# A change to a kernel

A Trainium2 kernel in raw Bass. Each change is traced through the code before it is run; then its result is given, and at the end why.

## The inputs

From the reference program:

~~~python
D_MODEL = 1024
BATCH = 1
SEQ = 256
DEPTH = 2
DA_HEADS = 4
DA_HEAD_DIM = 64
DA_WIDTH = DA_HEADS * 2 * DA_HEAD_DIM
CONV_CH = 512
CONV_WIDTH = 31
SB_HEADS = 8
SB_HEAD_DIM = 64
SB_WIDTH = SB_HEADS * SB_HEAD_DIM
N_BRANCH = 3
Q_BLOCK = 128
ROPE_THETA = 10000.0
MAX_POS_OFFSET = 1024
EPS = 1e-6
NEG_INF = -1e30
IN_SIZES = (DA_WIDTH, DA_WIDTH, DA_WIDTH, 2 * CONV_CH, SB_WIDTH, SB_WIDTH, SB_WIDTH, N_BRANCH * D_MODEL)
IN_COLS = sum(IN_SIZES)
IN_SPLITS = tuple(int(v) for v in np.cumsum(IN_SIZES)[:-1])
N_EXPERTS = 64
TOP_K = 8
N_GROUPS = 8
TOPK_GROUPS = 4
EXPERT_FF = 256
SHARED_FF = 256
ROUTED_SCALE = 2.5
EXPERT_BLOCK = 128
CTX_LEN = 256
GRID_W = 64
N_EVEN = (DEPTH + 1) // 2
N_ODD = DEPTH // 2
M_HEADS = 4
M_HEAD_DIM = D_MODEL // M_HEADS
M_WIDTH = M_HEADS * M_HEAD_DIM
M_CHUNK = 128
M_CONV = 3
P_WINDOWS = (2, 4, 8, 16)
P_GROUPS = len(P_WINDOWS)
P_GROUP_DIM = D_MODEL // P_GROUPS
P_WIDTH = P_GROUPS * P_GROUP_DIM
AB_WIDTH = M_WIDTH + P_WIDTH
def setup_inputs(seed=0):
    out = dict(first_inputs(seed))
    for name, value in second_inputs(seed + 1).items():
        if name != "x":
            out[name + "_2"] = value
    return out
def setup_inputs(seed=0):
    import zlib
    import numpy as np
    out = dict(_drawn_inputs(seed))
    spreads = {}
    factors = {'norm_mix_g': 4.078,
     'qn_g': 5.141,
     'kn_g': 6.735,
     'lam_q1': 4.167,
     'lam_k1': 6.063,
     'subln_g': 4.576,
     'b_dw': 5.315,
     'conv_ln_g': 6.273,
     'conv_ln_b': 8.0,
     'b_proj_b': 5.381,
     'g_pre_2': 3.778,
     'g_post_2': 7.163,
     'ab_mnorm_2': 22.421,
     'ab_pool_scale_2': 8.0,
     'c_sink_2': 64.0,
     'lam_q2': 2.858}
    for name, (base, spread) in spreads.items():
        noise = np.random.default_rng([zlib.crc32(name.encode()), seed]).standard_normal(out[name].shape)
        drawn = base * np.exp(spread * noise) if base else spread * noise
        out[name] = __import__('jax').numpy.asarray(drawn.astype(out[name].dtype))
    for name, factor in factors.items():
        out[name] = (out[name] * factor).astype(out[name].dtype)
    return out
~~~

## The kernel

This version passes the check below. Parts that the changes do not touch are left out, as marked.

~~~python
import math
from contextlib import ExitStack
import numpy as np
import concourse.bass as bass
from concourse import mybir
F32 = mybir.dt.float32
I32 = mybir.dt.int32
U32 = mybir.dt.uint32
ALU = mybir.AluOpType
ACT = mybir.ActivationFunctionType
AX = mybir.AxisListType.X
P = 128
# ... lines 13 to 34 left out
def make_consts():
# ... lines 36 to 63 left out
    before = np.where(p[:, None] < p[None, :], 0.0, NEG)
# ... lines 65 to 76 left out
    for i in range(2):
        q = i * P + p
        ok = np.abs(q[:, None] - t[None, :]) <= 128
        assert ok[:, i * P:(i + 1) * P].all()
# ... lines 81 to 93 left out
class Signal:
    def __init__(self, sem, name, table, ps):
        self.sem, self.name, self.table, self.ps, self.n = sem, name, table, ps, 0
# ... lines 97 to 107 left out
    def all(self):
        return self.sem, self.n
class Kit:
    def __init__(self, nc, ctx, I, consts, out):
        self.nc, self.ctx, self.I, self.consts, self.out = nc, ctx, I, consts, out
        self.te, self.ac, self.ve, self.gp, self.sp = nc.tensor, nc.scalar, nc.vector, nc.gpsimd, nc.sync
        self.ev, self.ps = {}, {}
        self.pe = Signal(self.sem("matmul_done"), "pe", self.ev, self.ps)
        self.act = Signal(self.sem("act_done"), "act", self.ev, self.ps)
        self.dve = Signal(self.sem("dve_done"), "dve", self.ev, self.ps)
# ... lines 118 to 151 left out
        if self.over or (self.need is not None and self.need not in K.ev):
# ... lines 153 to 159 left out
def run(K, programs, lasting=()):
# ... lines 161 to 181 left out
def meet(K, eng, own, name, wait=True):
    K.ev[("end", name, own.name)] = own.all()
# ... lines 184 to 193 left out
    def __init__(self, K, at=0):
        self.K, self.at = K, at
# ... lines 196 to 205 left out
def memory(K):
    nc, ctx = K.nc, K.ctx
    K.cst = K.sb("cst", [P, K.consts.shape[1]])
    K.ring_t = K.sb("ring", [P, UNITS * UNIT])
    K.xT = K.sb("xT", [P, 8, 512])
    K.hT = K.sb("hT", [P, 4096])
    K.par = K.sb("par", [P, 928])
    K.ar = K.sb("ar", [P, AR_COLS])
    K.banks = [ctx.enter_context(nc.psum_tensor(f"ps{i}", [P, 512], F32)) for i in range(8)]
    K.wdw = [K.sb(f"wdw{l}", [P, 124]) for l in range(LAYERS)]
    K.pmisc = K.sb("pmisc", [P, P])
    K.cosT, K.sinT = K.sb("cosT", [P, 256]), K.sb("sinT", [P, 256])
    K.landed = [K.sem(f"ring_landed{i}") for i in range(UNITS + 1)]
    K.mod_kept = [nc.dram_tensor(f"mod_kept{i}", (8, D), F32).ap() for i in range(4)]
    K.s_more = [[K.sem(f"more_landed{l}{i}") for i in range(2)] for l in range(LAYERS)]
    K.more = [[Signal(K.sem(f"more_{n}{l}"), n, K.ev, K.ps) for n in ("pe", "act", "dve")] for l in range(LAYERS)]
    K.h = K.hT[:, 0:2048].rearrange("p (k t) -> p k t", k=8)
    K.merged = K.hT[:, 2048:4096].rearrange("p (k t) -> p k t", k=8)
    K.ident, K.ones = C(K, "ident"), C(K, "ones")
# ... lines 225 to 230 left out
    K.craw = col(24).rearrange("p (c k) -> p c k", c=3)
    K.cact = col(24).rearrange("p (c k) -> p c k", c=3)
    K.bmod = [col(48).rearrange("p (j k) -> p j k", j=6) for _ in range(LAYERS)]
    K.bmod2 = [col(24).rearrange("p (j k) -> p j k", j=3) for _ in range(2)]
    K.gmix, K.gffn, K.gpre, K.gpost = [[col(8) for _ in range(2)] for _ in range(4)]
    K.brow = [col(64) for _ in range(LAYERS)]
    K.bgate, K.sink = col(4), col(16)
    K.mods = [col(48).rearrange("p (c j k) -> p c j k", c=1, j=6) for _ in range(LAYERS)]
    K.mods2 = [col(48).rearrange("p (c j k) -> p c j k", c=2, j=3) for _ in range(2)]
    K.neglam, K.sublnS = [[col(1) for _ in range(LAYERS)] for _ in range(2)]
    K.lams, K.lexp = col(4), col(4)
    K.amix, K.affn = [[col(8) for _ in range(LAYERS)] for _ in range(2)]
    K.sc2, K.gt2 = [[col(16).rearrange("p (s k) -> p s k", s=2) for _ in range(2)] for _ in range(2)]
    K.e_x, K.t_x = [[col(MORE) for _ in range(LAYERS)] for _ in range(2)]
    K.e_int = [col(MORE).bitcast(I32) for _ in range(LAYERS)]
    K.n_int = [col(1).bitcast(I32) for _ in range(LAYERS)]
# ... lines 247 to 253 left out
def ring_plan(K):
    I = K.I
    def cols(key, w, c0, n, units):
        src = w.rearrange("(p k) n -> p k n", k=8)[:, :, c0:c0 + n]
# ... lines 258 to 262 left out
        src = w.rearrange("(k p) n -> p k n", k=8)[:, 4 * q:4 * q + 4, :]
        K.plan(key, 2, [(lambda f: k_major(f, D, 4), src)])
    def rows(key, w, k, units):
        src = w.rearrange("(c p) n -> p c n", c=k)
# ... lines 267 to 278 left out
    def apart(l, e):
        up_at, down_at = None, None
        if e < 2:
            free = [("proj_ps", l, 2, 7), ("mod", *later_parts(l)[-1])]
# ... lines 283 to 290 left out
    def mod(name, l, j):
        for q in range(2):
            cols((name, l, j, q), I["w_mod" if name == "mod" else "w_mod_2"][l], j * D + q * 512, 512, 2)
    for j in (1, 0):
        mod("mod", 0, j)
    for l in range(LAYERS):
        if l == 1:
            mod(*early_parts(l)[0])
        for n, b in enumerate((1, 2, 0, 3)):
            for q in range(2):
                cols(("in", l, b, q), I["w_in"][l], b * D + q * 512, 512, 2)
            for key in early_parts(l)[n:n + 1] if l == 0 else ():
                mod(*key)
        gate(l, 0)
        for key in later_parts(l)[:BESIDE]:
            mod(*key)
        for b, n in enumerate(("w_proj_a", "w_proj_b", "w_proj_c")):
# ... lines 308 to 310 left out
            for key in later_parts(l)[BESIDE + b:BESIDE + b + 1]:
                mod(*key)
# ... lines 313 to 342 left out
    K.loads = []
# ... lines 344 to 351 left out
        K.flat[key] = K.ring_t[:, pos * UNIT:(pos + units) * UNIT]
        K.loads.append((key, [("used", *x[2]) for x in under], [(dst(K.flat[key]), src) for dst, src in parts]))
        pos += units
def sp_program(K):
# ... lines 356 to 358 left out
    sp.dma_start(K.bmod[0], K.I["b_mod"][0].rearrange("(j p k) -> p j k", j=6, k=8)).then_inc(K.s_part, 16)
# ... lines 360 to 367 left out
        for dst, src in parts:
# ... lines 369 to 380 left out
    K.rows, K.lamrow, K.posi = arena(3, P), arena(8, 64), arena(256)
    K.posf, K.ang, K.rn, K.wrap = [arena(256) for _ in range(4)]
    K.rt0 = arena(2, 1024)
    K.xin = K.hT[:, 0:2048].rearrange("p (i d) -> p i d", i=2)
    I = K.I
    K.misc, at = [], 0
    K.misc_rows = []
# ... lines 388 to 405 left out
    K.n_rows = at
    K.PM = {k: K.pmisc[:, o:o + n] for k, o, n in K.misc}
def act_params(K):
    ac, I = K.ac, K.I
# ... lines 410 to 413 left out
def pool_params(K):
    I = K.I
    K.gp.wait_ge(*(yield ("ring", "mod", 0, 1, 1)))
    def load(dst, src, slow=False):
        K.gp.dma_start(dst, src, allow_slow_non_contiguous=slow).then_inc(K.s_par, 16)
# ... lines 419 to 422 left out
    for dst, src in K.misc_rows:
# ... lines 424 to 427 left out
    for l in range(LAYERS):
        if l == 1:
            load(K.bmod[l], I["b_mod"][l].rearrange("(j p k) -> p j k", j=6, k=8))
# ... lines 431 to 445 left out
def pe_mod_rows(K, name, l, j, col, only=None):
# ... lines 447 to 460 left out
def pe_mod_first(K, j):
    te, rows = K.te, pe_mod_rows(K, "mod", 0, j, first_cond(K))
    while (yield from step(rows)):
        pass
    for n in range(2):
        b = yield from K.bank(("mod", "mod", 0, j))
        if n == 0:
            te.wait_ge(*(yield ("mod_row", "mod", 0, j, 1)))
        for k in range(4):
            ins = te.transpose(b[:, k * P:(k + 1) * P], K.rt0[:, j, (4 * n + k) * P:(4 * n + k + 1) * P], K.ident)
        ins.then_inc(*K.pe("mod_turned", j, n, ps=b))
def early_parts(l):
    return [("mod", 0, j) for j in range(2, 6)] if l == 0 else [("mod", 1, 5)]
def later_parts(l):
    if l == 0:
        return [("mod", 1, j) for j in range(5)]
# ... lines 477 to 490 left out
        K.ac.wait_ge(*(yield ("mod_ps", *parts[n], q)))
        if q == 0 and n >= 2:
            K.ac.wait_ge(*(yield ("mod_kept", *parts[n - 2])))
        K.ac.activation(K.rt1[n % 2][:, q * 512:(q + 1) * 512], K.ps[("mod_ps", *parts[n], q)][:, :],
                        ACT.Copy).then_inc(*K.act("mod_row", *parts[n], q))
        yield PAUSE
def pe_mod_later(K, l, n0, n1, bank=None):
    for name, q, j in later_parts(l)[n0:n1]:
        col = first_cond(K) if name == "mod" else (lambda kk: K.cact2[:, kk, :])
        yield from pe_mod_rows(K, name, q, j, col, only=bank)
def act_mod_later(K, l, n0, n1):
    first = len(early_parts(l))
    for n in range(n0, min(n1, len(later_parts(l)))):
        yield from act_mod_row(K, l, first + n)
def pool_mods(K, l, n0, n1):
    gp, parts = K.gp, early_parts(l) + later_parts(l)
    for n in range(n0, min(n1, len(parts))):
        key = parts[n]
        r = 4 if key[0] == "mod" else 8
        kept, col = K.mod_kept[n % 4], K.mcol[n]
        gp.wait_ge(*(yield ("mod_row", *key, 1)))
        if n >= 4:
            gp.wait_ge(*(yield ("mod_col", *parts[n - 4])))
        gp.dma_start(kept[0:r, :], K.rt1[n % 2][0::P // r, :]).then_inc(K.s_kept, 16)
        K.n_kept += 16
        K.ev["mod_kept", *key] = (K.s_kept, K.n_kept)
        gp.wait_ge(*K.ev["mod_kept", *key])
        gp.dma_start(col[:, 0:r, :], kept[0:r, :].rearrange("r (p k) -> p r k", k=8)).then_inc(K.s_col, 16)
        K.ev["mod_col", *key] = (K.s_col, K.n_kept)
def dve_mod_sum(K, dst, src, bias, key):
    ve = K.ve
    ve.tensor_reduce(dst, src, AX, ALU.add).then_inc(*K.dve())
    ve.wait_ge(*K.dve.all())
    ve.tensor_tensor(dst, dst, bias, ALU.add).then_inc(*K.dve(*key))
def dve_mod_part(K, l, key):
    name, q, j = key
    col = K.mcol[(early_parts(l) + later_parts(l)).index(key)]
    K.ve.wait_ge(*(yield ("mod_col", *key)))
    if name == "mod":
        dve_mod_sum(K, K.mods[q][:, 0, j, :], col[:, 0:4, :].rearrange("p t k -> p k t"), K.bmod[q][:, j, :], ("mod", *key))
        return
    for c in range(2):
        dve_mod_sum(K, K.mods2[q][:, c, j, :], col.rearrange("p (t c) k -> p c k t", c=2)[:, c], K.bmod2[q][:, j, :],
                    ("mod", *key) if c == 1 else ())
def pe_turn_in(K, src, c0):
    for i in range(2):
        for k0 in (0, 4):
            b = yield from K.bank(("xT0", c0, i, k0))
            for k in range(k0, k0 + 4):
                ins = K.te.transpose(b[:, (k - k0) * P:(k - k0 + 1) * P], src[:, i, k::8], K.ident)
            ins.then_inc(*K.pe("x_turned", c0, i, k0, ps=b))
def act_turned_in(K, c0):
    for i in range(2):
        for k0 in (0, 4):
            K.ac.wait_ge(*(yield ("x_turned", c0, i, k0)))
            K.ac.activation(K.xT[:, k0:k0 + 4, c0 + i * P:c0 + (i + 1) * P],
                            K.ps["x_turned", c0, i, k0][:, :].rearrange("p (k t) -> p k t", k=4),
                            ACT.Copy).then_inc(*K.act("xT0", c0, i, k0))
def act_mod_first(K, j):
    for q in range(2):
        K.ac.wait_ge(*(yield ("mod_ps", "mod", 0, j, q)))
        dst = K.rt0[:, j, :].rearrange("p (k f) -> p f k", k=8)[:, q * 64:(q + 1) * 64, :]
        K.ac.activation(dst, K.ps["mod_ps", "mod", 0, j, q][:, :].rearrange("p (f k) -> p f k", k=8),
                        ACT.Copy).then_inc(*K.act("mod_row", "mod", 0, j, q))
def pe_start(K):
    te = K.te
    te.wait_ge(K.s_first, 16)
    te.wait_ge(K.s_x, 16)
    yield from pe_turn_in(K, K.xin, 256)
    yield from pe_norm(K, ("mix", 0), 256, K.sq8)
    te.wait_ge(*(yield ("cact",)))
    yield from pe_mod_first(K, 1)
    yield from pe_mod_first(K, 0)
def act_start(K):
    ac = K.ac
    ac.wait_ge(K.s_c, 48)
    ac.activation(K.cact, K.craw, ACT.Silu).then_inc(*K.act("cact"))
    yield from act_turned_in(K, 256)
    ac.wait_ge(K.s_first, 16)
    yield from act_norm_sum(K, ("mix", 0), 256, 256, K.sq8, K.r1,
# ... lines 571 to 586 stand in the diff
    for l in range(LAYERS):
        b = yield from K.bank(("wdw", l))
        te.transpose(b[:, 0:124], K.rows[0:124, l, :],
                     K.ident[0:124, 0:124]).then_inc(*K.pe("wdw_turned", l, ps=b))
    b = yield from K.bank(("misc",))
    te.transpose(b[:, 0:K.n_rows], K.rows[0:K.n_rows, 2, :],
                 K.ident[0:K.n_rows, 0:K.n_rows]).then_inc(*K.pe("misc_turned", ps=b))
def act_tables(K):
    ac = K.ac
    ac.wait_ge(*(yield ("params",)))
    ac.wait_ge(*(yield ("misc",)))
    ac.wait_ge(*(yield ("sin_arg",)))
    ac.activation(K.sinT[:, :], K.ang, ACT.Sin).then_inc(*K.act("sin"))
    ac.wait_ge(*(yield ("cos_arg",)))
    ac.activation(K.cosT[:, :], K.rn, ACT.Sin).then_inc(*K.act("cos"))
    ac.wait_ge(*(yield ("lams",)))
    ac.activation(K.lexp, K.lams, ACT.Exp).then_inc(*K.act("lexp"))
def dve_tables(K):
    ve, own = K.ve, K.dve.all
    ve.wait_ge(*(yield ("params",)))
    for l in range(LAYERS):
        ve.wait_ge(*(yield ("wdw_turned", l)))
        ve.tensor_copy(K.wdw[l][:, :], K.ps["wdw_turned", l][:, 0:124]).then_inc(*K.dve("wdw", l))
    ve.wait_ge(*(yield ("misc_turned",)))
    ve.tensor_copy(K.pmisc[:, 0:K.n_rows], K.ps["misc_turned",][:, 0:K.n_rows]).then_inc(*K.dve("misc"))
    two_pi, magic, half = 2.0 * math.pi, 1.5 * 2.0 ** 23, 3.1415925
    c1, c2 = 6.28125, 0.00193500518798828125
    ang, rn = K.ang, K.rn
    ve.tensor_copy(K.posf, K.posi.bitcast(I32)).then_inc(*K.dve())
    ve.wait_ge(*own())
    ve.tensor_scalar(ang, K.posf, C(K, "inv"), None, ALU.mult).then_inc(*K.dve())
    ve.wait_ge(*own())
    ve.tensor_scalar(rn, ang, 1.0 / two_pi, magic, ALU.mult, ALU.add).then_inc(*K.dve())
    ve.wait_ge(*own())
    ve.tensor_scalar(rn, rn, magic, None, ALU.subtract).then_inc(*K.dve())
    for cc in (c1, c2, two_pi - c1 - c2):
        ve.wait_ge(*own())
        ve.scalar_tensor_tensor(ang, rn, -cc, ang, ALU.mult, ALU.add).then_inc(*K.dve())
    ve.wait_ge(*own())
    ve.tensor_scalar(ang, ang, half, -half, ALU.min, ALU.max).then_inc(*K.dve("sin_arg"))
    ve.wait_ge(*own())
    ve.tensor_scalar(rn, ang, math.pi / 2, None, ALU.add).then_inc(*K.dve())
    ve.wait_ge(*own())
    ve.tensor_scalar(K.wrap, rn, math.pi, -two_pi, ALU.is_gt, ALU.mult).then_inc(*K.dve())
    ve.wait_ge(*own())
    ve.tensor_tensor(rn, rn, K.wrap, ALU.add).then_inc(*K.dve())
    ve.wait_ge(*own())
    ve.tensor_scalar(rn, rn, half, -half, ALU.min, ALU.max).then_inc(*K.dve("cos_arg"))
    for l in range(LAYERS):
        for q in range(2):
            row = K.lamrow[:, 4 * l + 2 * q, :]
            ve.tensor_tensor(row, row, K.lamrow[:, 4 * l + 2 * q + 1, :], ALU.mult).then_inc(*K.dve())
            ve.wait_ge(*own())
            ve.tensor_reduce(K.lams[:, 2 * l + q:2 * l + q + 1], row, AX, ALU.add).then_inc(*K.dve())
    K.dve.also("lams")
    ve.wait_ge(*(yield ("lexp",)))
    for l in range(LAYERS):
        ve.tensor_tensor(K.neglam[l], K.lexp[:, 2 * l + 1:2 * l + 2], K.lexp[:, 2 * l:2 * l + 1],
                         ALU.subtract).then_inc(*K.dve())
        ve.wait_ge(*own())
        ve.tensor_scalar(K.neglam[l], K.neglam[l], -LAM_INIT[l], None, ALU.add).then_inc(*K.dve())
        ve.tensor_scalar(K.sublnS[l], K.PM["subln_g", l], 1.0 - LAM_INIT[l], None, ALU.mult).then_inc(*K.dve())
def act_norm_sum(K, tag, c0, n, sq, r, before, table=True):
    ac = K.ac
    if table:
        ac.preload_act_table_set(LN_EXP)
    for k in range(0, 8, 2):
        for key in before(k):
            ac.wait_ge(*(yield key))
        ac.activation(sq[:, k:k + 2, :], K.xT[:, k:k + 2, c0:c0 + n], ACT.Square).then_inc(*K.act("sq", tag, k))
    ac.wait_ge(*(yield ("norm_sum", tag)))
    ac.activation(r, K.ps["norm_sum", tag][:, 0:n], ACT.Ln, bias=C(K, "eps"), scale=1.0 / D).then_inc(*K.act())
    ac.wait_ge(*K.act.all())
    ac.activation(r, r, ACT.Exp, scale=-0.5).then_inc(*K.act("rstd", tag))
def act_norm_shift(K, tag, n, h, shift):
    for k in range(8):
        for s in range(n // 256):
            seg = slice(s * 256, (s + 1) * 256)
            K.ac.wait_ge(*(yield ("normed", tag, k, s)))
            K.ac.activation(h[:, k, seg], h[:, k, seg], ACT.Identity,
                            bias=shift[s][:, k:k + 1]).then_inc(*K.act("h", tag, k, s))
def act_norm(K, tag, c0, n, h, shift, sq, r, before, table=True):
# ... lines 669 to 678 left out
    ve = K.ve
# ... lines 680 to 685 left out
def dve_scale(K, dst, part, gain):
    K.ve.scalar_tensor_tensor(dst, part, 1.0, gain, ALU.add, ALU.mult).then_inc(*K.dve())
def layer_memory(K):
    arena = Arena(K)
    K.sq8, K.r1 = arena(8, 256), arena(256)
    arena = Arena(K)
    K.qR, K.kR = arena(4, 256), arena(4, 256)
    K.va, K.vc = arena(2, 512), arena(2, 512)
    K.hpad, K.acc = arena(4, 286), arena(4, 256)
    K.qc, K.kc = K.merged[:, 0:4, :], K.merged[:, 4:8, :]
    keep = arena.at
    K.q_raw, K.q_sq, K.q_t1, K.q_r = [[arena(2, 256) for _ in range(2)] for _ in range(4)]
    arena = Arena(K, keep)
    K.oa, K.oc = arena(4, 256), arena(4, 256)
    K.diff = [dict(s=arena(2, 256), a=arena(256), st=arena(8), at=arena(3, P), o=arena(256)) for _ in range(2)]
    K.stick_z, K.stick_e = [[arena(384) for _ in range(2)] for _ in range(2)]
    K.lnm, K.lnr = arena(256), arena(256)
    K.rt1 = [arena(1024) for _ in range(2)]
    K.mcol = [arena(8, 8) for _ in range(6)]
    room = arena(256)
    K.mcol += [room[:, n * 64:(n + 1) * 64].rearrange("p (a b) -> p a b", a=8) for n in range(4)]
    K.cact2 = room.rearrange("p (a b) -> p a b", a=8)
    K.gate_a = K.xT[:, :, 0:256]
    K.ob = K.hpad[:, :, 0:256]
    arena = Arena(K)
    K.f_y, K.sg = [arena(256) for _ in range(3)], arena(8, 256)
def mix_ready(K, l):
    return (lambda k: ()) if l == 0 else (lambda k: (("res", l - 1, k), ("res", l - 1, k + 1)))
def in_halves(K, l, b):
    return [k_major(K.flat["in", l, b, q], 512) for q in range(2)]
def pe_pair(te, b, w, h, c0):
    for c in range(2):
        ins = products(te, b[:, c * 256:(c + 1) * 256],
                       [(w[:, kk, c0 + c * P:c0 + (c + 1) * P], h[:, kk, :]) for kk in range(8)])
    return ins
def pe_projections(K, l):
    te, h = K.te, K.h
    if l > 0:
        yield from pe_norm(K, ("mix", l), 256, K.sq8)
        yield from pe_mod_early(K, l, 0)
    w = in_halves(K, l, 1)
    for i in range(2):
        b = yield from K.bank(("va", l, i))
        if i == 0:
            te.wait_ge(*(yield ("ring", "in", l, 1, 0)))
        for kk in range(8):
            if i == 0:
                te.wait_ge(*(yield ("h", ("mix", l), kk, 0)))
            ins = te.matmul(b[:, :], h[:, kk, i * P:(i + 1) * P], w[0][:, kk, :], start=(kk == 0), stop=(kk == 7))
        ins.then_inc(*K.pe("va_ps", l, i, ps=b))
    K.pe.also("used", "in", l, 1, 0)
    te.wait_ge(*(yield ("ring", "in", l, 1, 1)))
    for pr in range(2):
        b = yield from K.bank(("ua", l, pr))
        pe_pair(te, b, w[1], h, 2 * pr * P).then_inc(*K.pe("ua_ps", l, pr, ps=b))
    K.pe.also("used", "in", l, 1, 1)
    if l == 0:
        yield from pe_tables(K)
        yield from pe_mod_early(K, l, 0)
    w = in_halves(K, l, 2)
    te.wait_ge(*(yield ("ring", "in", l, 2, 0)))
    for pr in range(2):
        b = yield from K.bank(("glu_gate", l, pr))
        pe_pair(te, b, w[0], h, 2 * pr * P).then_inc(*K.pe("ug_ps", l, pr, ps=b))
    K.pe.also("used", "in", l, 2, 0)
    te.wait_ge(*(yield ("ring", "in", l, 2, 1)))
    for pr in range(2):
        b = yield from K.bank(("qc", l, pr))
        pe_pair(te, b, w[1], h, 2 * pr * P).then_inc(*K.pe("qc_ps", l, pr, ps=b))
    K.pe.also("used", "in", l, 2, 1)
    yield from pe_mod_early(K, l, 1)
    w = in_halves(K, l, 0)
    for it in range(4):
        b = yield from K.bank(("q_sq", l, it))
        if it % 2 == 0:
            te.wait_ge(*(yield ("ring", "in", l, 0, it // 2)))
        pe_pair(te, b, w[it // 2], h, 2 * (it % 2) * P).then_inc(*K.pe("q_ps", l, it, ps=b))
        if it % 2 == 1:
            K.pe.also("used", "in", l, 0, it // 2)
        if it > 0:
            yield from pe_turning(K, l, it - 1)
    yield from pe_mod_early(K, l, 2)
    w = in_halves(K, l, 3)
    b = yield from K.bank(("kc", l, 0))
    te.wait_ge(*(yield ("ring", "in", l, 3, 0)))
    pe_pair(te, b, w[0], h, 0).then_inc(*K.pe("kc_ps", l, 0, ps=b))
    yield from pe_turning(K, l, 3)
    b = yield from K.bank(("kc", l, 1))
    pe_pair(te, b, w[0], h, 2 * P).then_inc(*K.pe("kc_ps", l, 1, ps=b))
    K.pe.also("used", "in", l, 3, 0)
    te.wait_ge(*(yield ("ring", "in", l, 3, 1)))
    for i in range(2):
        b = yield from K.bank(("vc", l, i))
        products(te, b[:, :], [(h[:, kk, i * P:(i + 1) * P], w[1][:, kk, :])
                               for kk in range(8)]).then_inc(*K.pe("vc_ps", l, i, ps=b))
    K.pe.also("used", "in", l, 3, 1)
    yield from pe_mod_early(K, l, 3)
def pe_turning(K, l, it):
    te = K.te
    bs = yield from K.bank(("q_var", l, it))
    te.wait_ge(*(yield ("q_sq", l, it)))
    te.matmul(bs[:, :], C(K, "blk64"), K.q_sq[it % 2], start=True, stop=True).then_inc(*K.pe("q_ss", l, it, ps=bs))
    bw = yield from K.bank(("q_sin", l, it))
    te.matmul(bw[:, :], C(K, "swap_half"), K.q_raw[it % 2], start=True, stop=True).then_inc(*K.pe("q_sw", l, it, ps=bw))
def act_projections(K, l):
# ... lines 791 to 796 stand in the diff
        ac.activation(K.va[:, i, :], K.ps["va_ps", l, i][:, :], ACT.Copy).then_inc(*K.act("va", l, i))
    if l == 0:
        yield from act_tables(K)
    for pr in range(2):
        ac.wait_ge(*(yield ("ua_ps", l, pr)))
        if pr == 0:
            ac.wait_ge(*(yield ("pad_zero", l)))
        ac.activation(K.hpad[:, 2 * pr:2 * pr + 2, 30:286],
                      K.ps["ua_ps", l, pr][:, :].rearrange("p (c t) -> p c t", c=2),
                      ACT.Copy).then_inc(*K.act("ua", l, pr))
    yield from act_mod_early(K, l, 0)
    for pr in range(2):
        ac.wait_ge(*(yield ("ug_ps", l, pr)))
        ac.activation(K.q_sq[pr], K.ps["ug_ps", l, pr][:, :].rearrange("p (c t) -> p c t", c=2),
                      ACT.Sigmoid).then_inc(*K.act("glu_gate", l, pr))
    for pr in range(2):
        ac.wait_ge(*(yield ("qc_ps", l, pr)))
        ac.activation(K.qc[:, 2 * pr:2 * pr + 2, :], K.ps["qc_ps", l, pr][:, :].rearrange("p (c t) -> p c t", c=2),
                      ACT.Copy).then_inc(*K.act("qc", l, pr))
    yield from act_mod_early(K, l, 1)
    for it in range(4):
        gain = K.PM["qn_g" if it < 2 else "kn_g", l]
        ac.wait_ge(*(yield ("q_ps", l, it)))
        ps = K.ps["q_ps", l, it][:, :].rearrange("p (c t) -> p c t", c=2)
        if it >= 2:
            ac.wait_ge(*(yield ("q_turned", l, it - 2)))
            ac.wait_ge(*(yield ("q_ss", l, it - 2)))
        else:
            ac.wait_ge(*(yield ("glu", l, it)))
        ac.activation(K.q_raw[it % 2], ps, ACT.Copy, scale=gain).then_inc(*K.act("q_raw", l, it))
        ac.activation(K.q_sq[it % 2], ps, ACT.Square).then_inc(*K.act("q_sq", l, it))
        if it == 3:
            yield from act_mod_early(K, l, 2)
        ac.wait_ge(*(yield ("q_inv", l, it)))
        ac.activation(K.q_r[it % 2], K.q_r[it % 2], ACT.Sqrt).then_inc(*K.act("q_rstd", l, it))
    for pr in range(2):
        ac.wait_ge(*(yield ("kc_ps", l, pr)))
        ac.activation(K.kc[:, 2 * pr:2 * pr + 2, :], K.ps["kc_ps", l, pr][:, :].rearrange("p (c t) -> p c t", c=2),
                      ACT.Copy).then_inc(*K.act("kc", l, pr))
    for i in range(2):
        ac.wait_ge(*(yield ("vc_ps", l, i)))
        ac.activation(K.vc[:, i, :], K.ps["vc_ps", l, i][:, :], ACT.Copy).then_inc(*K.act("vc", l, i))
    yield from act_mod_early(K, l, 3)
def dve_conv(K, l, n0, n1):
    ve = K.ve
    for n in range(n0, n1):
        k, c = divmod(n, 4)
        tap = K.wdw[l][:, n:n + 1]
        if k == 0:
            ins = ve.tensor_scalar(K.acc[:, c, :], K.hpad[:, c, 0:256], tap, K.PM["b_dw", l][:, c:c + 1], ALU.mult,
                                   ALU.add)
        else:
            ve.wait_ge(*K.ev["conv", l, n - 4])
            ins = ve.scalar_tensor_tensor(K.acc[:, c, :], K.hpad[:, c, k:k + 256], tap, K.acc[:, c, :], ALU.mult,
                                          ALU.add)
        ins.then_inc(*K.dve("conv", l, n))
def dve_projections(K, l):
    ve, own = K.ve, K.dve.all
    dve_scale(K, K.amix[l], K.mods[l][:, 0, 1, :], K.gmix[l])
# ... lines 856 to 861 stand in the diff
        hp = K.hpad[:, 2 * pr:2 * pr + 2, 30:286]
        ve.wait_ge(*(yield ("glu_gate", l, pr)))
        ve.tensor_tensor(hp, hp, K.q_sq[pr], ALU.mult).then_inc(*K.dve("glu", l, pr))
    ve.wait_ge(*own())
    ve.wait_ge(*(yield ("pad_zero", l)))
    at = 0
    for pr in range(2):
        dve_conv(K, l, at, at + 14)
        at += 14
    cos = K.cosT[:, :].unsqueeze(1).to_broadcast([P, 2, 256])
    sin = K.sinT[:, :].unsqueeze(1).to_broadcast([P, 2, 256])
    for it in range(4):
        turned, pr = (K.qR, K.kR)[it // 2], it % 2
        r, t1, raw = K.q_r[it % 2], K.q_t1[it % 2], K.q_raw[it % 2]
        ve.wait_ge(*(yield ("q_ss", l, it)))
        ve.tensor_scalar(r, K.ps["q_ss", l, it][:, :].rearrange("p (c t) -> p c t", c=2), 1.0 / 64, EPS, ALU.mult,
                         ALU.add).then_inc(*K.dve("q_var", l, it))
        ve.wait_ge(*own())
        ve.reciprocal(r, r).then_inc(*K.dve("q_inv", l, it))
        ve.wait_ge(*(yield ("q_sw", l, it)))
        ve.tensor_tensor(t1, K.ps["q_sw", l, it][:, :].rearrange("p (c t) -> p c t", c=2), sin,
                         ALU.mult).then_inc(*K.dve("q_sin", l, it))
        ve.wait_ge(*own())
        ve.wait_ge(*(yield ("q_cos", l, it)))
        ve.tensor_tensor(t1, t1, raw, ALU.add).then_inc(*K.dve("q_turned", l, it))
        ve.wait_ge(*own())
        ve.wait_ge(*(yield ("q_rstd", l, it)))
        ve.tensor_tensor(turned[:, 2 * pr:2 * pr + 2, :], t1, r, ALU.mult).then_inc(*K.dve("rope", l, it))
        dve_conv(K, l, at, at + 9)
        at += 9
    for pr in range(2):
        dve_conv(K, l, at, at + 14)
        at += 14
def pool_projections(K, l):
    gp = K.gp
    gp.wait_ge(*(yield ("h", ("mix", l), 7, 0)))
    gp.memset(K.hpad[:, :, 0:30], 0.0).then_inc(*K.pool("pad_zero", l))
    if l == 0:
        yield from pool_mods(K, l, 0, 2)
    cos = K.cosT[:, :].unsqueeze(1).to_broadcast([P, 2, 256])
    for it in range(4):
        gp.wait_ge(*(yield ("q_sw", l, it)))
        gp.tensor_tensor(K.q_raw[it % 2], K.q_raw[it % 2], cos, ALU.mult).then_inc(*K.pool("q_cos", l, it))
    if l == 0:
        yield from pool_mods(K, l, 2, 3)
def pe_diff(K, l, heads, banks):
    te, M, n = K.te, K.diff[heads[0]], 0
    for hd in heads:
        for i in range(2):
            w = (i + 1) * P
            for mp in range(2):
                b = yield from K.bank(("d_s", l, hd, i, mp), only=banks[n % 2])
                n += 1
                rows = slice(mp * 64, mp * 64 + 64)
                te.matmul(b[:, 0:w], K.qR[rows, hd, i * P:(i + 1) * P], K.kR[rows, hd, 0:w], start=True,
                          stop=True).then_inc(*K.pe("d_qk", l, hd, i, mp, ps=b))
            yield from pause(4)
            b = yield from K.bank(("d_at", l, hd, i), only=banks[n % 2])
            n += 1
            te.wait_ge(*(yield ("d_a", l, hd, i)))
            for kb in range(i + 1):
                ins = te.transpose(b[:, kb * P:(kb + 1) * P], M["a"][:, kb * P:(kb + 1) * P], K.ident)
            ins.then_inc(*K.pe("d_turned", l, hd, i, ps=b))
            yield from pause(2)
        b = yield from K.bank(("d_oa", l, hd), only=banks[n % 2])
        v = [K.va[:, kb, hd * P:(hd + 1) * P] for kb in range(2)]
        te.wait_ge(*(yield ("d_at", l, hd, 1)))
        products(te, b[:, 0:P], [(v[0], M["at"][:, 0, :])])
        products(te, b[:, P:256], [(v[0], M["at"][:, 1, :]),
                                   (v[1], M["at"][:, 2, :])]).then_inc(*K.pe("d_pv", l, hd, ps=b))
        yield from pause(2)
        b = yield from K.bank(("d_rstd", l, hd), only=banks[(n + 1) % 2])
        n += 2
        te.wait_ge(*(yield ("d_sq", l, hd)))
        te.matmul(b[:, 0:256], K.ones, M["o"], start=True, stop=True).then_inc(*K.pe("d_ss", l, hd, ps=b))
        yield from pause(2)
def act_diff(K, l, heads):
    ac, M = K.ac, K.diff[heads[0]]
    s, st, at = M["s"], M["st"], M["at"]
    for hd in heads:
# ... lines 942 to 962 left out
        ac.wait_ge(*K.act.all())
        ac.activation(M["a"], M["a"], ACT.Exp, scale=-0.5).then_inc(*K.act("d_rstd", l, hd))
        yield PAUSE
def dve_diff(K, l, heads):
    ve, own, M = K.ve, K.dve.all, K.diff[heads[0]]
    s, st, a = M["s"], M["st"], M["a"]
    mask = C(K, "causal")
    for hd in heads:
        for i in range(2):
# ... lines 972 to 980 left out
            ve.tensor_reduce(st[:, 0:2], s[:, :, 0:w], AX, ALU.max).then_inc(*K.dve())
# ... lines 982 to 1030 left out
    ac, z, e = K.ac, K.stick_z, K.stick_e
# ... lines 1032 to 1052 left out
    ve, z, e = K.ve, K.stick_z, K.stick_e
# ... lines 1054 to 1081 left out
def act_conv(K, l):
    ac = K.ac
# ... lines 1084 to 1092 left out
    ac.wait_ge(*K.act.all())
    ac.activation(K.lnr, K.lnr, ACT.Exp, scale=-0.5).then_inc(*K.act("c_rstd", l))
def dve_conv_end(K, l):
    ve = K.ve
# ... lines 1097 to 1157 left out
def pe_merge(K, l):
    te, h = K.te, K.h
    K.ev["end", ("branches", l), "pe"] = K.pe.all()
# ... lines 1161 to 1198 left out
    ac = K.ac
# ... lines 1200 to 1216 left out
def dve_merge(K, l):
    ve, own, n = K.ve, K.dve.all, 0
# ... lines 1219 to 1242 left out
    for k in range(8):
        ve.wait_ge(*(yield ("out_ps", l, k)))
        x = K.xT[:, k, 256:512]
        ve.scalar_tensor_tensor(x, K.ps["out_ps", l, k][:, 0:256], K.mods[l][:, 0, 2, k:k + 1], x, ALU.mult,
# ... lines 1247 to 1249 left out
def pool_merge(K, l):
    if l == 0:
        late_consts(K)
    K.ev["end", ("branches", l), "pool"] = K.pool.all()
# ... lines 1254 to 1256 left out
    K.mk, K.posm = arena(2, 64), arena(2, 64)
    K.count, K.below = arena(1), arena(P)
    K.tok_w = arena(2, 64, 2)
    K.slot, K.slot_row = arena(PAIRS + 1, 2), arena(PAIRS + 1).bitcast(U32)
    keep = arena.at
    K.sc, K.bi, K.rep = arena(2, 64), arena(2, 64), arena(2, 64)
    K.s8, K.gs8, K.rank = arena(16, 8), arena(2, 8), arena(2, 8)
    K.cmp1, K.cmp2 = arena(2, 8, 8), arena(2, 8, 8)
    K.top8, K.den = arena(2, 8), arena(2)
    arena = Arena(K, keep + 1024)
    K.f_s, K.wT = [arena(2, P) for _ in range(2)], [arena(256) for _ in range(2)]
    K.u_b, K.g_b, K.o_b, K.t_b = arena(256), arena(256), arena(1024), arena(256)
# ... lines 1269 to 1352 left out
def act_moe_start(K, l):
    ac = K.ac
    yield from act_norm(K, ("ffn", l), 256, 256, K.h, [K.mods[l][:, 0, 3, :]], K.sq8, K.r1,
# ... lines 1356 to 1369 left out
def dve_moe_start(K, l):
    ve, own = K.ve, K.dve.all
    dve_scale(K, K.affn[l], K.mods[l][:, 0, 4, :], K.gffn[l])
# ... lines 1373 to 1385 left out
    for i in range(2):
# ... lines 1387 to 1398 left out
        ve.tensor_reduce(rank[:, i, :], cmp1[:, i], AX, ALU.add).then_inc(*K.dve())
# ... lines 1400 to 1415 left out
    ve.tensor_reduce(den, mk, AX, ALU.add).then_inc(*K.dve())
# ... lines 1417 to 1588 left out
def weights_turned(K, dve, p, w):
    K.ve.wait_ge(*dve.all())
    K.ve.tensor_scalar(w, C(K, "token_row"), K.slot[:, p, 0:1], K.slot[:, p, 1:2], ALU.is_equal, ALU.mult).then_inc(*dve())
def choose(K, dve, lists, x0, s):
# ... lines 1593 to 1596 left out
    for b in range(2):
# ... lines 1598 to 1600 left out
        for a, src in enumerate((posm, mk)):
            ve.wait_ge(*dve.all())
            ve.tensor_tensor(pick[:, b, a], src, one[:, b].unsqueeze(1).to_broadcast([P, 2, 64]),
                             ALU.mult).then_inc(*dve())
            ve.wait_ge(*dve.all())
            dst = at[:, b, :] if a == 0 else K.more_tok_w[:, b, :, 1]
            ve.tensor_reduce(dst, pick[:, b, a], AX, ALU.add).then_inc(*dve())
        ve.wait_ge(*dve.all())
        ve.tensor_scalar(at[:, b, :], at[:, b, :], t_x[:, x:x + 1], None, ALU.subtract).then_inc(*dve())
        ve.wait_ge(*dve.all())
        for i in range(2):
            ve.tensor_scalar(s[:, i, n], iota, at[:, b, i:i + 1], None, ALU.is_equal).then_inc(*dve())
def dve_listing(K, l):
    ve, own, iota = K.ve, K.dve.all, C(K, "iota")
# ... lines 1615 to 1635 left out
    ve.tensor_reduce(e_x, over, AX, ALU.add).then_inc(*K.dve())
# ... lines 1637 to 1641 left out
    ve.tensor_reduce(t_x, over, AX, ALU.add).then_inc(*K.dve())
# ... lines 1643 to 1732 left out
def more_blocks(K, l):
    for sig in (K.pe, K.act, K.dve):
        K.sp.wait_ge(*sig.all())
    total = K.nc.values_load(K.n_int[l][0:1, 0:1], min_val=0, max_val=MORE)
    def chain(q):
        with K.nc.If(total > 2 * q):
# ... lines 1739 to 1741 left out
            for eng, own in ((K.te, None), (K.ac, act), (K.ve, dve), (K.gp, None), (K.sp, None)):
                for sig in (pe, act, dve):
                    if eng is not K.te or sig is not pe:
                        eng.wait_ge(*sig.all())
# ... lines 1746 to 1841 left out
def dve_sum(K, l):
    for k in range(8):
        K.ve.wait_ge(*(yield ("y_turned", l, k)))
        o, x = K.banks[4 + k // 2][:, (k % 2) * 256:(k % 2) * 256 + 256], K.xT[:, k, 256:512]
        K.ve.scalar_tensor_tensor(x, o, K.mods[l][:, 0, 5, k:k + 1], x, ALU.mult, ALU.add).then_inc(*K.dve("res", l, k))
# ... lines 1847 to 1895 left out
def dve_scales2(K, l):
# ... lines 1897 to 1900 left out
    K.ve.wait_ge(*K.dve.all())
# ... lines 1902 to 1925 left out
def act_scan(K):
# ... lines 1927 to 1936 left out
    for d in range(2):
        if d == 1:
            ac.wait_ge(*(yield ("scan_turned", 0)))
        ac.wait_ge(*K.act.all())
        ac.activation(e, K.gates[0:4, 2 * d + 1, :], ACT.Abs).then_inc(*K.act())
        ac.wait_ge(*K.act.all())
        ac.activation(e, e, ACT.Exp, scale=-1.0).then_inc(*K.act())
        yield PAUSE
        ac.wait_ge(*K.act.all())
# ... lines 1946 to 1954 left out
def dve_scans(K, d, dst, src, op, init):
# ... lines 1956 to 1959 left out
    for s in range(2):
        a, o = segments(src)[:, s, ::-1], segments(dst)[:, s, ::-1]
        if s == 1:
            ve.wait_ge(*K.dve.all())
        ve.tensor_tensor_scan(o, a, a, init if s == 0 else dst[:, 0:1], op, ALU.bypass).then_inc(*K.dve())
def dve_scan(K):
    ve, own = K.ve, K.dve.all
# ... lines 1967 to 2056 left out
def dve_pools(K):
    ve, own = K.ve, K.dve.all
# ... lines 2059 to 2290 left out
def dve_heads(K):
    ve, own, cv = K.ve, K.dve.all, K.PM["conv"]
# ... lines 2293 to 2401 left out
def act_about_norm(K, t):
# ... lines 2403 to 2409 left out
    ac.wait_ge(*K.act.all())
    ac.activation(st[:, 3:4], st[:, 3:4], ACT.Exp, scale=-0.5).then_inc(*K.act("ab_rstd", t))
def act_next_norm(K, t):
# ... lines 2413 to 2415 left out
    ac.wait_ge(*K.act.all())
    ac.activation(K.ab_sq, tokens_of(K, t), ACT.Square, accum_out=st[:, 4:5]).then_inc(*K.act())
    ac.wait_ge(*K.act.all())
    ac.activation(st[:, 5:6], st[:, 4:5], ACT.Ln, bias=C(K, "eps"), scale=1.0 / D).then_inc(*K.act())
    ac.wait_ge(*K.act.all())
# ... lines 2421 to 2553 left out
def dve_attention_start(K):
    ve = K.ve
    for n, dst in enumerate(turned_pairs(K)):
# ... lines 2557 to 2563 left out
        ve.wait_ge(*K.dve.all())
# ... lines 2565 to 2668 left out
def dve_half(K, i):
    ve, own, M = K.ve, K.dve.all, K.head[i]
# ... lines 2671 to 2673 left out
    for ch in range(8):
# ... lines 2675 to 2680 left out
        for u in range(2):
            ve.wait_ge(*K.ev["a_s", ch, i, u])
            ve.tensor_reduce(st[:, 0, u:u + 1], K.ps["a_qk", ch, i, u][:, :], AX, ALU.max).then_inc(*K.dve())
# ... lines 2684 to 2734 left out
def act_output(K, i):
# ... lines 2736 to 2742 left out
    ac.wait_ge(*K.act.all())
    ac.activation(an[:, 3:4], an[:, 3:4], ACT.Exp, scale=-0.5).then_inc(*K.act("y_rstd", i))
def dve_output(K, i):
# ... lines 2746 to 2756 left out
    ve.wait_ge(*K.dve.all())
# ... lines 2758 to 2865 left out
~~~

## The check

Each version is built for the chip and then run in the instruction-level simulator with its race detector on. The run must end, and the outputs must be finite and agree with the reference within bounds. A version can fail by a data race, a semaphore race, a deadlock, NaN or inf, wrong values, a read of memory that it has not written, or a refusal by the build. The simulator fills memory that was never written with NaN and refuses most reads of bytes that still belong to an earlier tile. The race detector takes semaphore waits and drains, with what follows from them, as order. Queue order serves between TensorE's matmuls and transposes, except in the row-tile case below; on another engine it does not order a compute instruction's write after an earlier compute instruction's read, whatever the distance. It also counts as data races, when nothing orders them, two engines on one PSUM bank and 32-partition quadrant, reads included; two matmuls from different row tiles of one tiling mode into one bank and quadrant; and two Pool instructions in which different Q7 cores both read or both write the same 16 partitions, the cores being counted from each operand's start partition. A wait on an engine's compute instruction covers its earlier compute instructions. Most reads of SBUF or PSUM bytes last written under another tensor's name are refused, padding included.

## Change 1, to the kernel above

~~~diff
--- before.py
+++ after.py
@@ -571,16 +571,17 @@
                             lambda k: (("xT0", 256, 1, k // 4 * 4),))
     yield from act_mod_first(K, 1)
     yield from act_mod_first(K, 0)
+def dve_mod_first(K, j):
+    part = K.mods[0][:, 0, j, :]
+    for n in range(2):
+        K.ve.wait_ge(*(yield ("mod_turned", j, n)))
+        src = K.ps["mod_turned", j, n][:, :].rearrange("p (k g r) -> p k g r", k=4, g=4)[:, :, :, 0]
+        K.ve.tensor_reduce(part[:, 4 * n:4 * n + 4], src, AX, ALU.add).then_inc(*K.dve())
+    K.ve.wait_ge(*K.dve.all())
+    K.ve.tensor_tensor(part, part, K.bmod[0][:, j, :], ALU.add).then_inc(*K.dve("mod", "mod", 0, j))
 def dve_start(K):
     K.ve.wait_ge(K.s_part, 32)
-    for j in (1, 0):
-        part = K.mods[0][:, 0, j, :]
-        for n in range(2):
-            K.ve.wait_ge(*(yield ("mod_turned", j, n)))
-            src = K.ps["mod_turned", j, n][:, :].rearrange("p (k g r) -> p k g r", k=4, g=4)[:, :, :, 0]
-            K.ve.tensor_reduce(part[:, 4 * n:4 * n + 4], src, AX, ALU.add).then_inc(*K.dve())
-        K.ve.wait_ge(*K.dve.all())
-        K.ve.tensor_tensor(part, part, K.bmod[0][:, j, :], ALU.add).then_inc(*K.dve("mod", "mod", 0, j))
+    yield from dve_mod_first(K, 1)
 def pe_tables(K):
     te = K.te
     te.wait_ge(*(yield ("params",)))
@@ -791,6 +792,8 @@
     ac = K.ac
     if l > 0:
         yield from act_norm_sum(K, ("mix", l), 256, 256, K.sq8, K.r1, mix_ready(K, l))
+    else:
+        ac.wait_ge(*(yield ("mod", "mod", 0, 0)))
     yield from act_norm_shift(K, ("mix", l), 256, K.h, [K.mods[l][:, 0, 0, :]])
     for i in range(2):
         ac.wait_ge(*(yield ("va_ps", l, i)))
@@ -856,6 +859,7 @@
     ve.wait_ge(*own())
     yield from dve_norm(K, ("mix", l), 256, 256, K.h, [K.amix[l]], K.r1)
     if l == 0:
+        yield from dve_mod_first(K, 0)
         yield from dve_tables(K)
         ve.wait_ge(*own())
     for pr in range(2):
~~~

### Trace

**Step 1. The hunks.**
- Hunk 1 factors the body of `dve_start` into `dve_mod_first(K, j)`, touching `K.mods[0][:, 0, j, :]`, the PSUM banks of `("mod_turned", j, n)`, `K.bmod[0]` and the `dve` signal. `dve_start` now runs only j = 1.
- Hunk 2: `act_projections` gains an `else` for l = 0, in which ACT waits on `("mod", "mod", 0, 0)` before `act_norm_shift`.
- Hunk 3: `dve_projections` runs `dve_mod_first(K, 0)` after `dve_norm` and before `dve_tables`, for l = 0 only.
- No tensor, shape or index is new.

**Step 2. Does ACT still see the shift of j = 0?**
`act_norm_shift` reads `bias=shift[s][:, k:k + 1]` with shift `K.mods[0][:, 0, 0, :]`. Its waits on `("normed", tag, k, s)` used to cover the j = 0 sum, which stood earlier on DVE. Now those instructions come before the sum. The new ACT wait names `("mod", "mod", 0, 0)`, which is the key given to `then_inc(*K.dve("mod", "mod", 0, j))` on the final add. It stands before the loop over k, so k = 0, k = 3 and k = 7 are all behind it. That read is ordered.

**Step 3. Is there a cycle through the new wait?**
ACT in `act_projections` waits for the DVE add of j = 0. DVE reaches it after `dve_norm`, which needs `rstd` from `act_norm_sum`; ACT issued that in `act_start`. The add also needs `("mod_turned", 0, n)`. PE issues those in `pe_mod_first(K, 0)`, the last call of `pe_start`, which needs `mod_row` from `act_mod_first(K, 0)`, the last call of `act_start`. None of these waits for an `h` event. The printed lines show no cycle. The body of `dve_norm` is left out, but its output is what `act_norm_shift` updates afterwards.

**Step 4. Is a PSUM bank held so long that PE stalls?**
The turned rows of j = 0 use banks taken as `K.bank(("mod", "mod", 0, j))`, so they are released by the same event, now later. Counting takes with a simple rotation of eight: four for `xT0`, one for the norm, two for the rows of j = 1, two for its turns, two for the rows of j = 0, and two for its turns as takes 11 and 12 from zero. Next are va 13 and 14, ua 15 and 16, wdw 17 and 18, misc 19. Take 19 would reuse the bank of take 11. PE then waits for the j = 0 add, which on DVE precedes `dve_tables`, and the add does not need misc. The va takes use other banks under this count. The chooser in `K.bank` is left out, so the count is an estimate, but it suggests no block.

**Step 5. Does another engine write the sources early?**
The DVE reduce of j = 0 reads PSUM, held by the bank's release event. `K.rt0` is read only by PE's transposes, whose place is unchanged. `K.bmod[0]` was covered by `K.ve.wait_ge(K.s_part, 32)` at the start of `dve_start`, still ahead on the same queue.

**Step 6. Inside the function, and at hunk 3.**
For j = 0, the reduces write `part[:, 0:4]` and `part[:, 4:8]`, then `K.ve.wait_ge(*K.dve.all())` stands before the add reads `part`. After it come `dve_tables`, which waits for `("params",)` and `("wdw_turned", l)` and does not read that slice. Nothing there is unordered.

**Step 7. What now follows the j = 1 add?**
The two calls must be laid end to end. Old order on DVE:
1. reduce, reduce, wait all, add j = 1;
2. wait `mod_turned` 0, reduce, reduce, `K.ve.wait_ge(*K.dve.all())`, add j = 0;
3. `dve_scale(K, K.amix[l], K.mods[l][:, 0, 1, :], K.gmix[l])`.

The wait in the j = 0 round came after the j = 1 add had been counted, so it covered that add. With four increments per round removed down to numbers relative to the start: reduces 1 and 2, wait for 2, add 3, reduces 4 and 5, wait for 5, add 6. The wait for 5 covered add 3.

New order: reduces 1 and 2, wait for 2, add 3 writing `mods[0][:, 0, 1, :]`, then `dve_scale` reading `mods[0][:, 0, 1, :]` as its `part`. The only wait on own work in `dve_projections` is `ve.wait_ge(*own())`, and it stands after `dve_scale`. No unseen line lies between the function's start and the read.

Could the queue order suffice? The Trainium skill's page "VectorE: DVE Perf Modes" warns that the drain does not make a same-engine read after write safe without a semaphore, and the check accepts only semaphore waits and drains as order. The eight columns per partition are exactly the same bytes, and the value is a stream input of `scalar_tensor_tensor` on DVE.

**Step 8. Could a wait hide between the two functions?**
The DVE program that calls `dve_start` and then `dve_projections` is left out. A wait on the own signal there, or on another engine's event that follows add 3, would close the gap. `dve_scale` itself prints no wait, and `gmix` may well be under `s_part`, already waited for. ACT's and PE's later work does not depend on add 3 in the printed lines. No printed line orders the pair.

**Step 9. Weighing.**
The handoff of j = 0 to ACT is properly closed by the new wait, and no deadlock is visible. The removed j = 0 round took with it the wait that separated the write of the scale row from its read by `dve_scale`. The forecast is a data race on `K.mods[0][:, 0, 1, :]` between two DVE instructions, present on every schedule unless the unseen caller waits. Stale values would only be a consequence of the same fault.

Verdict before the run: it fails with a data race (chance of passing: 8 in 100).

### Result

The version failed with a data race.

~~~text
RaceCondition: Single-core race (core 0)
READ(par) without proper synchronization with prior op WRITE(par) which is DVE instruction #3, but this READ is only synchronized with DVE instructions through #2.
Prior Instruction I-231 : DVE TensorTensor wait:S[dve_done]>=2 out=[dt.float32@par_set+412:[[928, 128], [1, 8]]] in=[dt.float32@par_set+412:[[928, 128], [1, 8]], dt.float32@par_set+56:[[928, 128], [1, 8]]] op=AluOpType.add  update:S[dve_done]++1
Current Instruction I-248 : DVE TensorScalarPtr out=[dt.float32@par_set+608:[[928, 128], [1, 8]]] in=[dt.float32@par_set+412:[[928, 128], [1, 8]], 1, dt.float32@par_set+192:[[928, 128], [1, 8]]] op0=AluOpType.add reverse0=False op1=AluOpType.mult reverse1=False apply_transpose=False is_tensor_scalar_addr=False is_scalar_tensor_tensor=True is_tensor_tensor_scan=False negate_second_output=False  update:S[dve_done]++1
~~~

## Trying a fix

Step 7 found this. I-231, DVE instruction #3, is its add 3, writing `par` at 412; I-248 is `dve_scale`, reading those eight columns, ordered only through #2. An own-signal wait between them repairs it; ending `dve_start` with it keeps the deferral.

~~~diff
--- before.py
+++ after.py
@@ -583,4 +583,5 @@
     K.ve.wait_ge(K.s_part, 32)
     yield from dve_mod_first(K, 1)
+    K.ve.wait_ge(*K.dve.all())
 def pe_tables(K):
     te = K.te
~~~

The wait asks for the count of add 3 before `dve_scale` can read its result, and add 3 is already issued on the same queue, so no cycle arises. It takes no memory. The j = 0 sum reaches ACT through its named event. What remains is a second fault behind this one, such as a PSUM bank held longer under the left-out chooser in `K.bank`; that looks unlikely. Chance of passing: 90 in 100.

The patched version passed the check.

The run confirms that waiting for add 3 at the end of `dve_start` closes the race in the simulator; the patched version was not run on a chip. It cures the fault and orders no more than needed: the wait is for that add alone and runs once. Only an overlap of the add with `dve_scale` goes; the deferral stays. Hunks 2 and 3 passed with the patch, not alone.

## Why change 1 failed

The deciding rule is that program order on DVE does not make a read after write safe. The check takes only waits and drains as order there, and the Trainium skill's VectorE page reports stale reads on trn2 between consecutive DVE ops without a semaphore. Before the change, the wait inside the j = 0 round protected the pair. If the left-out caller puts no DVE instruction between the two, a chip is likely to be exposed too.

The trace in hindsight. The forecast was right; step 7 decided it, with the pair and counts that the message prints. Three side remarks are false, and none of them bears on the verdict. Step 7 speaks of four increments per round, but a round has three (two reduces and an add), as its own numbers 1 to 6 show. It also calls one `ve.wait_ge(*own())` the only wait on own work in `dve_projections`; the function has several, all after `dve_scale`. Step 8 says that ACT's and PE's later work does not depend on add 3 in the printed lines, but ACT's new wait for the add of j = 0 also covers add 3, an earlier DVE instruction, and the banks of the j = 1 turns are taken under `("mod", "mod", 0, 1)`, the event of that add, so by step 4's reading a later take of them waits for it. Step 8 left open whether the unseen caller waits between `dve_start` and `dve_projections`; the message settles that nothing there waits for add 3. Step 4 estimated the banks by a plain rotation, with the chooser in `K.bank` left out, and step 3 rested in part on the left-out body of `dve_norm`. The patched version passes with hunks 2 and 3 of the change still in place, so neither a deadlock nor a bank fault showed there in the simulator.

To carry over. When a block is moved out from between two accesses of the same bytes, at least one of them a write, that queue order does not order, list the waits that leave with it and check that another wait or a drain still orders the pair.
